# A change to a kernel

A Trainium2 kernel in raw Bass. Each change is traced through the code before it is run; then its result is given, and at the end why.

## The inputs

From the reference program:

~~~python
D_MODEL = 1024
BATCH = 1
SEQ = 256
DEPTH = 1
HEAD_DIM = 64
A_HEADS = 8
B_HEADS = 8
IDX_HEADS = 8
IDX_DIM = 64
DILATED_PATTERNS = ((128, 1), (512, 4), (2048, 16))
TOPK_MAX = 256
D_A = A_HEADS * HEAD_DIM
D_B = B_HEADS * HEAD_DIM
D_FF = ((8 * D_MODEL + 767) // 768) * 256
ROPE_THETA = 10000.0
RMS_EPS = 1e-6
BLOCK = 128
ATTN_SCALE = HEAD_DIM ** -0.5
IDX_SCALE = (IDX_DIM ** -0.5) * (IDX_HEADS ** -0.5)
IN_SPLITS = (D_A, D_A, D_A, D_B, HEAD_DIM, HEAD_DIM, IDX_HEADS * IDX_DIM, IDX_DIM, IDX_HEADS, D_MODEL, D_MODEL)
IN_OFFSETS = tuple(int(o) for o in np.cumsum(IN_SPLITS)[:-1])
D_IN = int(sum(IN_SPLITS))
MIX_WIDTH = D_MODEL
N_HEADS = (MIX_WIDTH // 2) // HEAD_DIM
N_KV_HEADS = 2
ATTN_WIDTH = N_HEADS * HEAD_DIM
KV_WIDTH = N_KV_HEADS * HEAD_DIM
CONV_CH = MIX_WIDTH - ATTN_WIDTH
CONV_GROUPS = CONV_CH // HEAD_DIM
CONV_W = 31
IN_WIDTH = ATTN_WIDTH + 2 * KV_WIDTH + 2 * CONV_CH
Q_BLOCK = 128
GRID_W = 64
ROPE_AXIS_DIM = HEAD_DIM // 2
def setup_inputs(seed=0):
    out = dict(first_inputs(seed))
    for name, value in second_inputs(seed + 1).items():
        if name != "x":
            out[name + "_2"] = value
    return out
def setup_inputs(seed=0):
    import zlib
    import numpy as np
    out = dict(_drawn_inputs(seed))
    spreads = {}
    factors = {'norm1_g_2': 3.384,
     'q_norm_g_2': 8.0,
     'k_norm_g_2': 8.0,
     'conv_b_2': 15.24,
     'conv_ln_g_2': 13.416,
     'conv_ln_b_2': 24.819,
     'norm2_g_2': 10.3,
     'final_g_2': 8.218}
    for name, (base, spread) in spreads.items():
        noise = np.random.default_rng([zlib.crc32(name.encode()), seed]).standard_normal(out[name].shape)
        drawn = base * np.exp(spread * noise) if base else spread * noise
        out[name] = __import__('jax').numpy.asarray(drawn.astype(out[name].dtype))
    for name, factor in factors.items():
        out[name] = (out[name] * factor).astype(out[name].dtype)
    return out
~~~

## The kernel

This version passes the check below. Parts that the changes do not touch are left out, as marked.

~~~python
from contextlib import ExitStack
import numpy as np
import concourse.bass as bass
from concourse import mybir
F32 = mybir.dt.float32
F32R = mybir.dt.float32r
U32 = mybir.dt.uint32
ALU = mybir.AluOpType
ACT = mybir.ActivationFunctionType
AX_X = mybir.AxisListType.X
P = 128
T = 256
TT = T // P
D = 1024
KD = D // P
HD = 64
NH = 8
FF = 2816
KF = FF // P
# ... lines 20 to 32 left out
NGATE = 2 * KD
# ... lines 34 to 44 left out
GRANULES = (["qi0", "qi1", "small", "qb0", "qb1", "qa0", "qa1", "ka0", "ka1", "va0", "va1"]
            + [f"gate{f}" for f in range(NGATE // 2)] + [f"up{u}" for u in range(KD // 2)]
            + [f"wo{q}" for q in range(4)]
            + [f"{n}{j}" for j in range(KF // 2) for n in ("ffg", "ffu")] + [f"dn{j}" for j in range(KF // 2)]
# ... lines 49 to 60 left out
        return first + 2 * (i % 2), i // 2
    return first + 2 * (i // 2), i % 2
PARTIAL = (["qi0", "qb0", "qa0", "ka0", "va0", "wo0", "wo2"] + [f"dn{j}" for j in range(KF // 2 - 1)]
           + ["q20", "wp1", "wp0"])
READ_BY = {"qi1": ("qi", 1), "small": ("small", 1), "qb1": ("qb", 1), "qa1": ("qa", 1), "ka1": ("ka", 1),
           "va1": ("va", 1), "wo1": ("out", 1, 0), "wo3": ("out", 1, 1), f"dn{KF // 2 - 1}": ("down", 1, 1),
# ... lines 67 to 73 stand in the diff
BRIDGE = {0: (0, 4, 4), 1: (0, 9, 5), 2: (0, 15, 5), 3: (8, 7, 5), "mean": 4}
SMALL = 3 * HD + NH
C_ID, C_COS, C_SIN, C_ACOS, C_ASIN = 0, 128, 256, 384, 512
C_MEAN, C_IOTA, C_LOGC, C_CAUSAL = 640, 768, 784, 784 + 512
NCONST = 784 + 1024
G_NORM, G_QK, G_TAP, G_CONV, G_KEYS = 0, 32, 160, 160 + CC * TAPS, 160 + CC * TAPS + 3 * CC
# ... lines 80 to 109 left out
class Psum:
# ... lines 111 to 113 left out
        self.at, self.order, self.uses, self.turn = {}, [], [0] * 8, dict.fromkeys(self.POOLS, 0)
        self.started = 0
    def plan(self, pool, name, bank=None):
        if bank is None:
            bank = self.POOLS[pool][self.turn[pool] % len(self.POOLS[pool])]
            self.turn[pool] += 1
        self.at[name] = (bank, self.uses[bank])
        self.order.append(name)
        self.uses[bank] += 1
    def bank(self, name):
        return self.banks[self.at[name][0]]
    def start(self, pe, name, freed=None):
        assert self.order[self.started] == name, (self.order[self.started], name)
        self.started += 1
        b, n = self.at[name]
        if freed:
            pe.wait_ge(*freed)
        elif n:
            pe.wait_ge(self.emptied[b], n)
        return self.banks[b]
    def fill(self, ins, name):
        ins.then_inc(self.filled[self.at[name][0]], 1)
    def full(self, eng, name):
        b, n = self.at[name]
        eng.wait_ge(self.filled[b], n + 1)
        return self.banks[b]
    def empty(self, ins, name, uses=1):
        ins.then_inc(self.emptied[self.at[name][0]], uses)
    def copied(self, eng, name):
        b, n = self.at[name]
        eng.wait_ge(self.emptied[b], n + 1)
# ... lines 145 to 169 left out
def plan_psum(ps):
# ... lines 171 to 219 left out
    attention("B")
    for c in range(KD):
        ps.plan("D", ("up", c))
    for half in range(2):
        for t in range(TT):
# ... lines 225 to 233 stand in the diff
            ps.plan(None, ("down", t, half), bank=(4, 5, 0, 1)[n])
    for t in range(TT):
        for half in range(2):
            ps.plan(None, ("norm", 2, t, half), bank=((3, 6), (2, 4))[t][half])
    for c in range(2):
# ... lines 239 to 273 left out
def kernel_body(nc, x_in, stream, consts_in, params_in, norm_final, norm2_g, final_g,
                           peer_u, peer_v, out):
    with ExitStack() as ctx:
        def sb(name, shape, dt=F32):
            return ctx.enter_context(nc.sbuf_tensor(name, shape, dt))
        def sem(name):
            return ctx.enter_context(nc.semaphore(name))
        slab = sb("slab", [P, SLAB])
        base = slab_base(nc, slab)
        def at(name, col, shape, dt=F32):
            assert col + int(np.prod(shape[1:])) <= SLAB, name
            return nc.alloc_sbuf_tensor_at(name, shape, dt, offset=base + 4 * col)
# ... lines 286 to 289 left out
        w_hi = [at(f"w_hi{r}", col, [P, GRAIN], F32R) for r, col in enumerate(hi_cols)]
        w_lo = [at(f"w_lo{r}", col, [P, GRAIN], F32R) for r, col in enumerate(lo_cols)]
        def parts_slot(n):
            return RING if n == NSPLIT - 1 else n % RING
        gates = at("gates", m0, [P, NGATE, T])
        q0 = m0 + NGATE * T
        qT = {n: at(f"qT_{n}", q0 + i * D, [P, 4, T]) for i, n in enumerate(("qi", "qb", "qa", "ka"))}
        qT["q2"] = qT["qi"]
        kT = at("kT", q0 + 4 * D, [P, 2, T])
        va = at("va", q0 + 4 * D + 512, [P, TT, 512])
# ... lines 300 to 305 stand in the diff
        conv_a = at("conv_a", m0 + 1144, [P, CC, T])
        conv_b = at("conv_b", m0 + 1144 + D, [P, CC, T])
        rstd_c = at("rstd_c", m0 + 1144 + 2 * D, [P, 2, T])
        n1 = (q0 + 4 * D - (m0 + KF * T)) // P
        tap_diag1 = at("tap_diag1", m0 + KF * T, [P, n1, P])
        tap_diag2 = at("tap_diag2", q0 + 4 * D + 512, [P, PE_TAPS - n1, P])
        tap_diag = [tap_diag1[:, i, :] for i in range(n1)] + [tap_diag2[:, i, :] for i in range(PE_TAPS - n1)]
        assert PE_TAPS - n1 <= 8
        ff_hi = at("ff_hi", m0, [P, KF, T], F32R)
        x0 = m0 + 12 * D
        wp = [parts_slot(GRANULES.index(f"wp{q}")) for q in range(4)]
        late_cols = [x0 + 6 * D, m0, m0 + 2 * D]
        w0 = x0 + 10 * D
        halves_of_late = {3: (w0 + D, w0 + 3 * D), 4: (x0 + 3 * D, w0 + 6 * D + 512)}
        half_query = {h: [at(f"raw_late{h}_{i}", col, [P, GRAIN // 2]) for i, col in enumerate(cols)] for h, cols in halves_of_late.items()}
        query_w = {h: raw[(NSPLIT + h) % RING] for h in range(RING)}
        query_w |= {5 + i: at(f"raw_late{5 + i}", col, [P, GRAIN]) for i, col in enumerate(late_cols)}
# ... lines 323 to 327 left out
        u_rows = [at(f"u_row{i}", col, [P, D]) for i, col in enumerate(u_cols)]
        v_rows = [at(f"v_row{i}", col, [P, D]) for i, col in enumerate(v_cols)]
        assert RING == 3 and len(set(u_cols + v_cols)) == 4 * BATCHES
        assert r0 + 2048 + 128 + 256 <= x0
        X = at("residual", x0, [P, TT, D])
        xs = at("normed_tokens", x0 + 2 * D, [P, TT, D])
        gain3 = xs[:, 0, :]
        merged_hi = at("merged_hi", x0 + 2 * D, [P, KD, T], F32R)
        diag = at("diag", x0 + 2 * D, [P, ETOP, P])
# ... lines 337 to 342 stand in the diff
        E_sb = at("E_sb", w0 + D, [P, 2, 512])
        PT = at("PT", w0 + 2 * D, [P, 2, 512])
        merged_lo = at("merged_lo", w0, [P, KD, T], F32R)
        relu = at("relu", w0 + 3 * D, [P, 2, 512])
        score = at("score", w0 + 4 * D, [P, TT, T])
        selected = at("selected", w0 + 4 * D + 512, [P, TT, T])
# ... lines 349 to 351 left out
        ff_lo = at("ff_lo", w0, [P, KF, T], F32R)
# ... lines 353 to 355 left out
        full = at("full", w0 + 5 * D + 512, [P, 4, 512])
# ... lines 357 to 368 left out
        flag, spare = little[:, 0:1], little[:, 1:9]
# ... lines 370 to 400 left out
        def table(at, t, n=HD):
# ... lines 402 to 410 left out
        ps = Psum(banks, filled, emptied)
# ... lines 412 to 432 left out
        gate_done = sem("gate_done")
        part_read = sem("part_read")
        high_done = sem("high_done")
        split_done = sem("split_done")
        dve_split = sem("low_part_on_vector_done")
# ... lines 438 to 443 stand in the diff
        act_step = sem("act_step")
        dve_step = sem("dve_step")
        head_sq_done = sem("head_sq_done")
        head_var_done = sem("head_var_done")
        head_root_done = sem("head_root_done")
# ... lines 449 to 483 left out
        def first_tap(eng, acc, c):
            return eng.tensor_scalar(acc, conv_in[:, c, 0:T], tap_weight(0, c),
                                     params[:, G_CONV + c:G_CONV + c + 1], ALU.mult, ALU.add)
        def next_tap(eng, out_ap, acc, tap, c):
            return eng.scalar_tensor_tensor(out_ap, conv_in[:, c, tap:tap + T], tap_weight(tap, c), acc, ALU.mult, ALU.add)
        def rows_of(rows, m):
            return rows[2 * m:2 * m + 2]
        def was_read(eng, n):
            name = GRANULES[n]
            if name in READ_BY:
                ps.full(eng, READ_BY[name])
# ... lines 495 to 498 left out
        def _(sp):
# ... lines 500 to 515 left out
            def load_query(h):
                if h in half_query:
                    for half, home in enumerate(half_query[h]):
# ... lines 519 to 539 left out
            for half in range(2):
                cols = slice(half * 512, (half + 1) * 512)
                sp.wait_ge(fout_done, half + 1)
                sp.dma_start(out[0:P, cols], X[:, 0, cols]).then_inc(out_done, 16)
            for half in (1, 0):
                cols = slice(half * 512, (half + 1) * 512)
# ... lines 546 to 549 left out
        def _(pe):
            mm = nc.tensor.matmul
            parts_read = [0]
            def mm3(out_ap, left, right, first, last, resumed=False):
                mm(out_ap, left[0], right[0], start=first, stop=False, skip_group_check=resumed)
                mm(out_ap, left[0], right[1], start=False, stop=False, skip_group_check=resumed)
                return mm(out_ap, left[1], right[0], start=False, stop=last, skip_group_check=resumed)
# ... lines 557 to 566 left out
            def granule(name, k):
                low_part(name)
                return parts_of(name, k)
            def cut(pair, *index):
                return [x[index] for x in pair]
# ... lines 572 to 575 left out
            hT = (hT_hi, hT_lo)
            yT = (yT_hi, yT_lo)
            everything = slice(None)
            def keep_warm(n, bank=y_bank):
                for _ in range(n):
                    mm(bank[:, 0:P], ident, ident, start=True, stop=True)
            def normed_turn(i):
                begin, between, end = BRIDGE[i]
                keep_warm(begin)
                for t, half in norm_pieces(i):
# ... lines 586 to 593 left out
                    ps.fill(ins, name)
                keep_warm(end, banks[0] if i == 3 else y_bank)
            def halves_of(fresh):
                if fresh is None:
                    return [range(KD)]
                def wait(half):
                    for t in range(TT):
                        ps.copied(pe, ("norm", fresh, t, half))
                    return range(4 * half, 4 * half + 4)
                return (wait(half) for half in range(2))
            def by_parts(name, ws, source, chunks, outs, shaped, first, last, by_tile=False):
                def high_products(t):
# ... lines 606 to 608 left out
                    for k, w in zip(chunks, ws[0]):
                        for x in source:
                            mm(out, x[:, k, t * P:(t + 1) * P], w, start=first and k == chunks[0] and x is source[0], stop=False)
                def low_products(t):
                    out = shaped(outs[t])
                    for k, w in zip(chunks, ws[1]):
                        ins = mm(out, source[0][:, k, t * P:(t + 1) * P], w, start=False, stop=last and k == chunks[-1])
# ... lines 616 to 631 left out
            def tokens(name, granules, source, tail=(), fresh=None, parts=None):
                opened = [(name, t) + tail for t in range(TT)]
                for half, gname in enumerate(granules):
                    if fresh is not None:
                        for t in range(TT):
                            ps.copied(pe, ("norm", fresh, t, half))
# ... lines 638 to 642 left out
                for t in range(TT):
                    ps.fill(done[t], (name, t) + tail)
            def narrow(name, gname, source, width):
                opened = [(name, t) for t in range(TT)]
                n = GRANULES.index(gname)
                ws = [[w[n % RING][:, k * width:k * width + T] for k in range(KD)] for w in (w_hi, w_lo)]
                done = by_parts(gname, ws, source, range(KD), opened, lambda out: ps.bank(out)[:, 0:T], True, True)
                for t in range(TT):
                    ps.fill(done[t], opened[t])
            def channels(bank, c, w, col, source, chunks, first=0, beside=False):
                for k in chunks:
                    ins = mm3(bank[:, c * T:(c + 1) * T], cut(w, everything, k - first, slice(col, col + P)),
                              cut(source, everything, k), k == first and not beside, k == chunks[-1],
                              beside or chunks[0] > first)
                return ins
            def pair(gname, name, fresh=None):
                w = granule(gname, KD)
                bank = ps.start(pe, name)
                for chunks in halves_of(fresh):
# ... lines 662 to 667 stand in the diff
                    ins = nc.tensor.transpose(bank[:, c * P:(c + 1) * P], source(c), ident)
                ps.fill(ins, name)
            def turn_queries(name, b, count, tiles=range(TT)):
                for t in tiles:
                    pe.wait_ge(rotated_done, count + t)
# ... lines 673 to 675 left out
            tokens("qi", ("qi0", "qi1"), hT, fresh=0)
# ... lines 677 to 683 left out
            def index_unit(n):
# ... lines 685 to 687 left out
                for i, h in enumerate(heads):
                    rows = slice(HD * (h % 2), HD * (h % 2) + HD)
                    ins = mm(bank[:, i * nk:(i + 1) * nk], qT["qi"][rows, h // 2, t * P:(t + 1) * P],
                             kT[rows, 0, 0:nk], start=True, stop=True)
                ps.fill(ins, ("index", n))
            for t in range(TT):
                ps.copied(pe, ("turn", "qi", t))
            ps.copied(pe, ("turn", "k"))
# ... lines 696 to 703 left out
            def scores(kind, index, queries, key_of, s):
                _, t, j = units(kind)[s]
                nk = nkeys(kind, t) * P
                if kind == "G" and j == 0:
                    ps.copied(pe, ("turn", "q2", t))
                freed = (exp_done, 8 * index + s - 1) if kind == "G" and s >= 2 else None
                bank = ps.start(pe, ("scores",) + units(kind)[s], freed=freed)
                for i, h in enumerate(pair_of(j)):
                    rows = slice(HD * (h % 2), HD * (h % 2) + HD)
                    ins = mm(bank[:, i * nk:(i + 1) * nk], queries[rows, h // 2, t * P:(t + 1) * P],
                             key_of(h)[rows, 0:nk], start=True, stop=True)
                ps.fill(ins, ("scores",) + units(kind)[s])
            def attention(kind, index, queries, key_of, value_of, in_front_of_last_turn=None):
                todo = units(kind)
                for s in range(len(todo) + 2):
# ... lines 719 to 721 left out
                    if f is not None:
                        pair(f"gate{f}", ("gate", f))
# ... lines 724 to 737 left out
                    if s >= 2:
                        _, t, j = todo[s - 2]
                        nb = nkeys(kind, t)
                        ps.copied(pe, ("probs",) + todo[s - 2])
                        if j == 0 and 2 * index + t:
                            pe.wait_ge(y_emptied, 2 * index + t)
                        for i, h in enumerate(pair_of(j)):
                            for kb in range(nb):
                                ins = mm(y_bank[:, h * HD:(h + 1) * HD], PT[:, (s - 2) % 2, (i * nb + kb) * P:(i * nb + kb + 1) * P],
# ... lines 747 to 756 left out
            def mean_of_conv(half):
# ... lines 758 to 760 left out
                else:
                    pe.wait_ge(parts_added, 1)
                    ps.copied(pe, ("taps",))
                for c in range(2 * half, 2 * half + 2):
                    ins = mm(ps.bank(("mean",))[:, 0:T], mean_w, conv_a[:, c, :], start=c == 0, stop=c == CC - 1)
                if half == 1:
                    ps.fill(ins, ("mean",))
            def var_of_conv(t):
                bank = ps.start(pe, ("var", t))
                pe.wait_ge(square_done, t + 1)
                for c in range(CC):
                    ins = mm(bank[:, 0:P], mean_w, conv_b[:, c, t * P:(t + 1) * P], start=c == 0, stop=c == CC - 1)
                ps.fill(ins, ("var", t))
            def taps(steps):
                for i in steps:
                    if i == 0:
                        pe.wait_ge(tap_diag_done, 1)
                        ps.copied(pe, ("conv", 3))
                        ps.start(pe, ("taps",))
                    ins = mm(ps.bank(("taps",))[:, 0:T], tap_diag[i], conv_in[:, 3, TAPS - PE_TAPS + i:TAPS - PE_TAPS + i + T],
                             start=i == 0, stop=i == PE_TAPS - 1)
                    if i == PE_TAPS - 1:
                        ps.fill(ins, ("taps",))
# ... lines 784 to 786 left out
            for name in ("qa", "ka"):
                for t in range(TT):
                    ps.copied(pe, ("turn", name, t))
            for t in range(TT):
                ps.copied(pe, ("va", t))
            for t in range(TT):
                ps.copied(pe, ("turn", "qb", t))
# ... lines 794 to 796 left out
            for c in range(KD):
                w = granule(f"up{c // 2}", KD)
                bank = ps.start(pe, ("up", c))
                for i in range(2):
                    if c == 0:
                        for t in range(TT):
                            ps.copied(pe, ("y", "AB"[i], t))
                    part = [x[:, 4 * i:4 * i + 4, :] for x in w]
                    ins = channels(bank, i, part, (c % 2) * P, yT, range(4 * i, 4 * i + 4), 4 * i)
                ps.fill(ins, ("up", c))
            def merged_half(half):
                for c in range(4 * half, 4 * half + 4):
                    ps.copied(pe, ("up", c))
            for half in range(2):
                tokens("out", (f"wo{2 * half}", f"wo{2 * half + 1}"), (merged_hi, merged_lo), tail=(half,),
# ... lines 812 to 819 stand in the diff
                for i in range(2):
                    k = 2 * j + i
                    ins = mm3(bank[:, :], cut((ff_hi, ff_lo), everything, k, slice(t * P, (t + 1) * P)),
                              cut(w, everything, i, slice(half * 512, (half + 1) * 512)), k == 0, k == KF - 1)
                return ins
            def down_granule(j):
                low_part(f"dn{j}")
                pe.wait_ge(ff_done, j + 1)
            last = KF // 2 - 1
# ... lines 829 to 835 left out
            for half in range(2):
# ... lines 837 to 839 left out
                ps.fill(down_part(last, 0, half), ("down", 0, half))
# ... lines 841 to 843 left out
            for half in range(2):
                ps.fill(down_part(last, 1, half), ("down", 1, half))
            normed_turn(2)
            for c in range(2):
                pair(f"conv{c}", ("conv", c), fresh=None if c else 2)
            narrow("kv2", "kv", hT, T)
            tokens("q2", ("q20", "q21"), hT)
            for c in range(2, CC):
                pair(f"conv{c}", ("conv", c))
# ... lines 853 to 855 left out
            ps.copied(pe, ("turn", "k2"))
            attention("G", 2, qT["q2"], lambda h: kT[:, h // 4, :], lambda kb, h: v2[:, kb, (h // 4) * HD:(h // 4 + 1) * HD])
            def out_products(q, t, *parts):
# ... lines 859 to 861 left out
                for part in parts:
                    w = w_parts[part == "low weights"]
                    y = yT_lo if part == "low tokens" else yT_hi
                    for k in range(4):
                        ins = mm(acc, y[:, 4 * (q // 2) + k, t * P:(t + 1) * P], w[:, k], start=first and part == "high" and k == 0,
                                 stop=last and part == "low tokens" and k == 3)
                return ins
            def high_tokens(q, t):
                high_part(f"wp{q}")
                out_products(q, t, "high")
                low_part(f"wp{q}")
                return out_products(q, t, "low weights")
            def turn_of_out(t, half):
                ps.copied(pe, ("out2", t, half))
# ... lines 876 to 880 left out
                ps.fill(ins, name)
            def query_weights(h):
# ... lines 883 to 886 left out
                if h in half_query:
                    parts = [home[:, :].rearrange("p (k n) -> p k n", k=KD // 2) for home in half_query[h]]
                    return lambda k, cols: parts[k // 4][:, k % 4, cols]
                whole = query_w[h][:, :].rearrange("p (k n) -> p k n", k=KD)
                return lambda k, cols: whole[:, k, cols]
            def query_of_tile(h, t, fresh=False, between=None):
# ... lines 893 to 895 left out
                for half in range(2):
                    if fresh:
                        ps.copied(pe, ("norm", 3, t, half))
                    for c in range(2):
                        if between and half == 0 and c == 1:
                            between()
                        for k in range(4 * half, 4 * half + 4):
                            ins = mm(bank[:, c * P:(c + 1) * P], w(k, slice(c * P, (c + 1) * P)), hT_whole[:, k, t * P:(t + 1) * P],
                                     start=c == 0 and k == 0, stop=k == KD - 1, skip_group_check=True)
                ps.fill(ins, name)
            def query_of_head(h):
                w = query_weights(h)
                bank = ps.start(pe, ("query", h))
                for c in range(2):
                    for k in range(KD):
                        ins = mm(bank[:, c * T:(c + 1) * T], w(k, slice(c * P, (c + 1) * P)), hT_whole[:, k, :], start=k == 0, stop=k == KD - 1)
                ps.fill(ins, ("query", h))
            def score_tile(bank, h, t, at):
                for i in range(2):
                    ins = mm(bank[:, at + i * NKEY:at + (i + 1) * NKEY], query[:, h % 2, i, t * P:(t + 1) * P], keysT[:, i, :],
                             start=True, stop=True)
                return ins
            def tile_scores(h, t, freed=None):
                ps.copied(pe, ("query", h, t))
                ps.fill(score_tile(ps.start(pe, ("match", h, t), freed=freed), h, t, 0), ("match", h, t))
            def head_scores(h):
                ps.copied(pe, ("query", h))
# ... lines 923 to 925 left out
                ps.fill(ins, ("match", h))
            ps.copied(pe, ("y", "G", 0))
            for q in range(2):
                ps.start(pe, ("out2", 0, q))
                high_tokens(q, 0)
                out_products(q, 0, "low tokens")
# ... lines 932 to 934 left out
            ps.fill(out_products(2, 0, "low tokens"), ("out2", 0, 0))
            high_tokens(3, 0)
            turn_of_out(0, 0)
            ps.fill(out_products(3, 0, "low tokens"), ("out2", 0, 1))
            query_of_tile(0, 0, fresh=True, between=lambda: turn_of_out(0, 1))
# ... lines 940 to 945 left out
            ps.copied(pe, ("y", "G", 1))
            for q in (1, 0):
                partly_read(f"wp{q}", out_products(q, 1, "low tokens"))
            pe.wait_ge(conv_out, 2)
            for q in (2, 3):
                high_tokens(q, 1)
                ps.fill(out_products(q, 1, "low tokens"), ("out2", 1, q % 2))
# ... lines 953 to 955 left out
            query_of_tile(0, 1, fresh=True)
# ... lines 957 to 1005 left out
        def _(act):
# ... lines 1007 to 1079 left out
            def high_of_norm(i, halves=range(2)):
                for piece, (t, half) in enumerate(norm_pieces(i)):
# ... lines 1082 to 1084 left out
                    activation(hT_hi[:, 4 * half:4 * half + 4, t * P:(t + 1) * P],
# ... lines 1086 to 1090 left out
            def copy_turned(name, out_ap, scale=1.0):
                bank = ps.full(act, name)
                ps.empty(activation(out_ap, bank[:, :].rearrange("p (c t) -> p c t", c=4), ACT.Copy, scale=scale), name)
            def index_relu(n):
# ... lines 1095 to 1097 left out
                ps.empty(activation(relu[:, n % 2, :], bank[:, :], ACT.Relu), ("index", n))
            def attention(kind, index, base):
                todo = units(kind)
                for s in range(len(todo) + 1):
                    if s < len(todo):
# ... lines 1103 to 1107 left out
                        for i, h in enumerate(pair_of(j)):
# ... lines 1109 to 1123 left out
                    if f is not None:
                        prepare(f"gate{f}")
                        bank = ps.full(act, ("gate", f))
                        ps.empty(activation(gates[:, 2 * f:2 * f + 2, :], bank[:, :].rearrange("p (c t) -> p c t", c=2),
                                            ACT.Copy), ("gate", f))
                    if s >= 1:
# ... lines 1130 to 1134 left out
                        ps.empty(activation(PT[:, (s - 1) % 2, 0:n], bank[:, 0:n], ACT.Copy), name)
# ... lines 1136 to 1141 left out
            def squares_of_conv():
                for t in range(TT):
                    if t == 0:
                        act.wait_ge(center_done, 1)
                    else:
                        ps.copied(act, ("mean",))
                    mine = slice(t * P, (t + 1) * P)
                    activation(conv_b[:, :, mine], conv_a[:, :, mine], ACT.Square).then_inc(square_done, 1)
            def sigmoid_of_gates(half):
                for f in (4, 5) if half == 0 else (6, 7):
                    ps.copied(act, ("gate", f))
                part = gates[:, :, :].rearrange("p (g c) t -> p g (c t)", g=2)[:, :, half * 4 * T:(half + 1) * 4 * T]
                activation(part, part, ACT.Sigmoid).then_inc(gate_done, 1)
# ... lines 1155 to 1162 left out
            ps.empty(activation(kT[:, :, :].rearrange("p w t -> p (w t)"), ps.full(act, name)[:, :], ACT.Copy), name)
# ... lines 1164 to 1174 left out
            for t in range(TT):
                bank = ps.full(act, ("va", t))
                ps.empty(activation(va[:, t, :], bank[:, :], ACT.Copy), ("va", t))
# ... lines 1178 to 1183 left out
            for c in range(KD):
# ... lines 1185 to 1191 left out
            act.dma_start(final_gain, final_g).then_inc(final_done, 16)
            high_of_norm(1)
            def high_of_ff(j):
                act.wait_ge(ff_full, j + 1)
                activation(ff_hi[:, 2 * j:2 * j + 2, :], full[:, j % 4, :].rearrange("p (c t) -> p c t", c=2),
# ... lines 1197 to 1206 stand in the diff
            high_of_ff(KF // 2 - 1)
            prepare(f"dn{KF // 2 - 1}", 1)
            both_sums()
            high_of_norm(2)
            def gate_of_conv(c, ahead=RING - 1):
# ... lines 1212 to 1233 left out
            ps.empty(activation(kT[:, :, :].rearrange("p w t -> p (w t)"), ps.full(act, name)[:, :], ACT.Copy), name)
# ... lines 1235 to 1240 left out
            for t in range(TT):
                mine = slice(t * P, (t + 1) * P)
                ps.copied(act, ("var", t))
                activation(rstd_c[:, 1, mine], rstd_c[:, 0, mine], ACT.Sqrt).then_inc(lroot_done, 1)
            warm(ACT.Silu)
            for t in range(TT):
                mine = slice(t * P, (t + 1) * P)
                act.wait_ge(lnorm_done, t + 1)
                for c in range(CC):
                    ins = activation(conv_b[:, c, mine], conv_a[:, c, mine], ACT.Silu,
# ... lines 1251 to 1255 left out
            def sums_of_tile(t):
                n = TT * 4 + t
                for half in range(2):
                    ps.copied(act, ("out2", t, half))
# ... lines 1260 to 1263 left out
            def copy_query_tile(h, t):
                bank = ps.full(act, ("query", h, t))
                ps.empty(activation(query[:, h, :, t * P:(t + 1) * P], bank[:, 0:2 * P].rearrange("p (w t) -> p w t", w=2), ACT.Copy),
# ... lines 1267 to 1271 left out
            def copy_query(h):
                bank = ps.full(act, ("query", h))
                ps.full(act, ("match", h - 2) if h > 3 else ("match", h - 2, 1))
                ps.empty(activation(query[:, h % 2, :, :], bank[:, :].rearrange("p (w t) -> p w t", w=2), ACT.Copy), ("query", h))
# ... lines 1276 to 1336 left out
        def _(dve):
# ... lines 1338 to 1391 left out
            def residual(name, then=None, parts=None):
                for t, half in parts or halves_in_order(name):
                    bank = ps.full(dve, (name, t, half))
                    part = X[:, t, half * 512:(half + 1) * 512]
# ... lines 1396 to 1435 left out
            def index_sum(n):
# ... lines 1437 to 1439 left out
                for i, h in enumerate(heads):
                    part = relu[:, n % 2, i * nk:(i + 1) * nk]
# ... lines 1442 to 1475 left out
            def conv_taps(n):
                for tap, c in my_taps[:n]:
# ... lines 1478 to 1485 left out
                    if (tap, c) == (TAPS - 1, 1):
                        dve.wait_ge(dve_step, steps[0])
                        v.memset(flag[:, :], 0.0).then_inc(conv_done, 1)
                        dve.wait_ge(conv_done, 1)
                del my_taps[:n]
            def attention(kind, index, bias):
                todo = units(kind)
                for s in range(len(todo)):
# ... lines 1494 to 1499 left out
                    pair = negmax[:, index, t, pair_of(j)[0]:pair_of(j)[1] + 1:2]
                    if kind == "G":
                        v.tensor_reduce(pair, bank[:, 0:2 * nk].rearrange("p (h n) -> p h n", h=2), AX_X, ALU.max,
                                        negate=True).then_inc(max_done, 1)
                    else:
# ... lines 1505 to 1509 left out
                        ps.empty(v.scalar_tensor_tensor(scaled, bank[:, 0:2 * nk].rearrange("p (h n) -> p h n", h=2), SCALE,
                                                        row(bias(t)[:, 0:nk], 2, nk), ALU.mult, ALU.add), name)
                        ps.copied(dve, name)
                        v.tensor_reduce(pair, scaled, AX_X, ALU.max, negate=True).then_inc(max_done, 1)
# ... lines 1514 to 1537 left out
            def score_bank_read(unit):
# ... lines 1539 to 1541 left out
                ps.empty(v.memset(flag[:, :], 0.0), name, NH // 2)
                ps.copied(dve, name)
            def conv_end():
# ... lines 1545 to 1547 left out
                v.tensor_tensor(conv_a[:, 2, :], conv_a[:, 2, :], conv_p[:, :], ALU.add).then_inc(parts_added, 1)
                bank = ps.full(dve, ("taps",))
                ps.empty(v.tensor_tensor(conv_a[:, 3, :], conv_a[:, 3, :], bank[:, 0:T], ALU.add), ("taps",))
            def center_conv():
                bank = ps.full(dve, ("mean",))
                for t in range(TT):
                    mine = slice(t * P, (t + 1) * P)
# ... lines 1555 to 1557 left out
                    else:
                        ps.empty(ins, ("mean",))
            def low_of_y(kind, index, t):
                base = 4 if kind == "B" else 0
                where = (slice(None), slice(base, base + 4), slice(t * P, (t + 1) * P))
                dve.wait_ge(y_high, 2 * index + t + 1)
                ps.empty(v.tensor_tensor(yT_lo[where], ps.bank(("y", kind, t))[:, :].rearrange("p (c t) -> p c t", c=4),
# ... lines 1565 to 1576 left out
            def low_of_merged(c):
                dve.wait_ge(merged_high, c + 1)
                ps.empty(v.tensor_tensor(merged_lo[:, c, :], ps.bank(("up", c))[:, 0:T], merged_hi[:, c, :].bitcast(F32),
                                         ALU.subtract), ("up", c))
            for c in range(KD):
# ... lines 1582 to 1587 left out
                v.tensor_tensor(bank[:, 0:T], bank[:, 0:T], other, ALU.add).then_inc(merged_sum, 1)
                if c:
                    low_of_merged(c - 1)
            low_of_merged(KD - 1)
# ... lines 1592 to 1604 left out
                gain_of_norm(1, 1, t)
            for t in range(TT):
                low_of_norm(1, 1, t)
            def low_of_ff(j):
                dve.wait_ge(ff_high, j + 1)
                part = (slice(None), slice(2 * j, 2 * j + 2))
# ... lines 1611 to 1622 stand in the diff
            for t in range(TT):
                for w in range(2):
                    gain = params[:, G_QK + w * HD:G_QK + (w + 1) * HD]
                    v.tensor_tensor(turn_tab[:, t, 2 * w, :], table(C_ACOS, t), gain, ALU.mult)
                    four = lambda ap: ap.rearrange("p (g s w) -> p g s w", g=2, s=2)
# ... lines 1628 to 1635 left out
            for i in range(4):
                cols = slice(i * 512, (i + 1) * 512)
# ... lines 1638 to 1661 left out
            def head_norm(n, bank, heads):
                b = n % 2
                dve.wait_ge(head_sq_done, n + 1)
                settle(v.tensor_reduce(head_ss[:, b, 0:heads], relu[:, b, 0:heads * HD].rearrange("p (h w) -> p h w", w=HD), AX_X, ALU.add))
                v.tensor_scalar(head_var[:, b, 0:heads], head_ss[:, b, 0:heads], 1.0 / HD, EPS, ALU.mult, ALU.add).then_inc(head_var_done, 1)
# ... lines 1667 to 1683 left out
            def conv_input(c):
                bank = ps.full(dve, ("conv", c))
                dve.wait_ge(conv_sig, c + 1)
                ps.empty(v.tensor_tensor(conv_in[:, c, PAD:PAD + T], bank[:, 0:T], conv_b[:, c, :], ALU.mult), ("conv", c))
                ps.copied(dve, ("conv", c))
# ... lines 1689 to 1692 left out
            for t in range(TT):
# ... lines 1694 to 1697 left out
                ps.empty(ins, ("kv2", t))
                ps.copied(dve, ("kv2", t))
                a, b = tmp[:, 1, 0:P], tmp[:, 1, P:2 * P]
                axial(t, 2, 1, a, b)
                pair = lambda ap: ap.rearrange("p (h w) -> p h w", h=2).unsqueeze(2).broadcast_to([P, 2, 2, HD])
                v.tensor_tensor(rotated[:, 0, t, 0:2 * P].rearrange("p (h s w) -> p h s w", h=2, s=2), pair(a), pair(b),
                                ALU.add).then_inc(rotated_done, 1)
# ... lines 1705 to 1707 left out
            for t in range(TT):
                bank = ps.full(dve, ("q2", t))
                ins = head_norm(TT + t, bank, NH)
                ps.empty(ins, ("q2", t))
                ps.copied(dve, ("q2", t))
                axial(t, NH, 0, rotated[:, 1, t, :], tmp[:, 1, :])
                v.tensor_tensor(rotated[:, 1, t, :], rotated[:, 1, t, :], tmp[:, 1, :], ALU.add).then_inc(rotated_done, 1)
# ... lines 1715 to 1720 left out
            for t in range(TT):
                bank = ps.full(dve, ("var", t))
                ps.empty(v.tensor_scalar(rstd_c[:, 0, t * P:(t + 1) * P], bank[:, 0:P], EPS, None, ALU.add), ("var", t))
            def layer_norm(t):
                mine = slice(t * P, (t + 1) * P)
                dve.wait_ge(lroot_done, t + 1)
                settle(v.reciprocal(rstd_c[:, 0, mine], rstd_c[:, 1, mine]))
                if t:
                    ps.copied(dve, ("mean",))
                v.tensor_tensor(conv_a[:, :, mine], conv_a[:, :, mine], row(rstd_c[:, 0, mine], CC, P), ALU.mult).then_inc(lnorm_done, 1)
            def low_of_conv(t):
                mine = slice(t * P, (t + 1) * P)
# ... lines 1733 to 1739 left out
            def turned_gain(t, half):
# ... lines 1741 to 1743 left out
                ps.empty(v.tensor_tensor(hT_whole[:, 4 * half:4 * half + 4, t * P:(t + 1) * P],
# ... lines 1745 to 1757 left out
            def experts_of(cols, nth, ready):
# ... lines 1759 to 1767 left out
                v.scalar_tensor_tensor(expert[:, 0, cols], c_part[:, 0, cols], float(NKEY), c_part[:, 1, cols], ALU.mult,
                                       ALU.add).then_inc(ready, 1)
            def choose_eight():
# ... lines 1771 to 1777 left out
                v.scalar_tensor_tensor(expert[:, 0, 0:1], s_idx[:, 0, 0, 0:1], float(NKEY), s_idx[:, 0, 1, 0:1], ALU.mult,
                                       ALU.add).then_inc(best_expert, 1)
# ... lines 1780 to 1841 left out
            def name_experts(b):
                v.scalar_tensor_tensor(expert[:, b, :], c_part[:, 0, :], float(NKEY), c_part[:, 1, :], ALU.mult,
                                       ALU.add).then_inc(experts_ready, 1)
# ... lines 1845 to 1898 left out
            v.memset(flag[:, :], 0.0).then_inc(u_free, BATCHES)
# ... lines 1900 to 1979 left out
            for half in range(2):
                cols = slice(half * 512, (half + 1) * 512)
                dve.wait_ge(v_free, BATCHES * NH * TT - (BATCHES // 2 if half == 0 else 0))
                v.tensor_tensor(X[:, 1, cols], ps.bank(("mix", 1, half))[:, :], acc[:, cols], ALU.add).then_inc(mixed, 1)
# ... lines 1984 to 1993 left out
        def _(pool):
# ... lines 1995 to 2021 left out
            for tap in range(TAPS - POOL_TAPS, TAPS):
# ... lines 2023 to 2028 left out
                if not first:
                    pool.wait_ge(pool_step, done)
                    nc.gpsimd.tensor_tensor(conv_p[:, :], conv_p[:, :], conv_m[:, :], ALU.add).then_inc(pool_step, 1)
# ... lines 2032 to 2168 left out
~~~

## The check

Each version is built for the chip and then run in the instruction-level simulator with its race detector on. The run must end, and the outputs must be finite and agree with the reference within bounds. A version can fail by a data race, a semaphore race, a deadlock, NaN or inf, wrong values, a read of memory that it has not written, or a refusal by the build. The simulator fills memory that was never written with NaN and refuses most reads of bytes that still belong to an earlier tile.

## Change 1, to the kernel above

~~~diff
--- before.py
+++ after.py
@@ -67,7 +67,8 @@
            "kv": ("kv2", 1), "q21": ("q2", 1), "wp2": ("out2", 1, 0), "wp3": ("out2", 1, 1)}
 READ_BY |= {f"gate{f}": ("gate", f) for f in range(NGATE // 2)}
 READ_BY |= {f"up{u}": ("up", 2 * u + 1) for u in range(KD // 2)}
-READ_BY |= {f"{n}{j}": (n, j) for j in range(KF // 2) for n in ("ffg", "ffu")}
+READ_BY |= {f"{n}{j}": (n, j, 1) for j in range(KF // 2) for n in ("ffg", "ffu")}
+FF_BANKS = (0, 1, 2, 3, 6)
 READ_BY |= {f"conv{c}": ("conv", c) for c in range(CC)}
 LOW_ON_DVE = f"dn{KF // 2 - 1}"
 SLAB = 47 * D + 512
@@ -225,9 +226,9 @@
             ps.plan(None, ("out", t, half), bank=3 + t if half == 0 else t)
     ps.turn["D"] = 2
     norm(1)
-    for j in range(KF // 2):
-        ps.plan("D", ("ffg", j))
-        ps.plan("D", ("ffu", j))
+    chunks = [(name, j, c) for j in range(KF // 2) for name in ("ffg", "ffu") for c in range(2)]
+    for i, chunk in enumerate(chunks):
+        ps.plan(None, chunk, bank=FF_BANKS[i % len(FF_BANKS)])
     for t in range(TT):
         for half in range(2):
             n = t * 2 + half
@@ -300,6 +301,7 @@
         r0 = q0 + 4 * D + 512 + D
         rotated = at("rotated", r0, [P, 2, TT, 512])
         yT_lo = at("yT_lo", r0, [P, KD, T], F32R)
+        ff_up = at("ff_up", r0, [P, 512])
         vb = at("vb", r0 + 2048, [P, TT, HD])
         v2 = at("v2", r0 + 2048 + 128, [P, TT, 2 * HD])
         conv_in = at("conv_in", m0, [P, CC, T + 2 * PAD])
@@ -337,6 +339,7 @@
         hT_hi = at("hT_hi", x0 + 4 * D, [P, KD, T], F32R)
         hT_lo = at("hT_lo", x0 + 6 * D, [P, KD, T], F32R)
         yT_hi = at("yT_hi", x0 + 8 * D, [P, KD, T], F32R)
+        hT_both = at("hT_high_and_low", x0 + 4 * D, [P, 2, KD, T], F32R)
         hT_whole = at("hT_whole", x0 + 4 * D, [P, KD, T])
         hn = at("hn", x0 + 8 * D, [P, TT, D])
         S_sb = at("S_sb", w0, [P, 2, 512])
@@ -438,6 +441,8 @@
         ht_full = sem("ht_full")
         ht_high = sem("ht_high")
         y_high = sem("y_high")
+        gate_summed = sem("ff_gate_summed")
+        silu_done = sem("ff_silu_done")
         ff_full = sem("ff_full")
         ff_high = sem("ff_high")
         ff_done = sem("ff_done")
@@ -662,6 +667,18 @@
                     for c in range(2):
                         ins = channels(bank, c, w, c * P, hT, chunks, beside=c == 1)
                 ps.fill(ins, name)
+            def pair_of_ff(name, j, fresh=None):
+                w = granule(f"{name}{j}", KD)
+                for chunks in halves_of(fresh):
+                    for c in range(2):
+                        bank = ps.start(pe, (name, j, c)) if chunks[0] == 0 else ps.bank((name, j, c))
+                        for k in chunks:
+                            high, low = cut(w, everything, k, slice(c * P, c * P + P))
+                            mm(bank[:, :].rearrange("p (s t) -> p s t", s=2), high, hT_both[:, :, k, :], start=k == 0, stop=False,
+                               skip_group_check=True)
+                            ins = mm(bank[:, 0:T], low, hT_hi[:, k, :], start=False, stop=k == KD - 1, skip_group_check=True)
+                        if chunks[-1] == KD - 1:
+                            ps.fill(ins, (name, j, c))
             def turn(source, name, n):
                 bank = ps.start(pe, name)
                 for c in range(n):
@@ -812,8 +829,8 @@
                        parts=None if half else merged_half)
             normed_turn(1)
             for j in range(KF // 2):
-                pair(f"ffg{j}", ("ffg", j), fresh=None if j else 1)
-                pair(f"ffu{j}", ("ffu", j))
+                pair_of_ff("ffg", j, fresh=None if j else 1)
+                pair_of_ff("ffu", j)
             def down_part(j, t, half):
                 w = parts_of(f"dn{j}", 2)
                 bank = ps.start(pe, ("down", t, half)) if j == 0 else ps.bank(("down", t, half))
@@ -1197,10 +1214,8 @@
                            ACT.Copy).then_inc(ff_high, 1)
             for j in range(KF // 2):
                 prepare(f"ffg{j}")
-                bank = ps.full(act, ("ffg", j))
-                if j >= 4:
-                    act.wait_ge(ff_done, j - 3)
-                ps.empty(activation(full[:, j % 4, :], bank[:, :], ACT.Silu), ("ffg", j))
+                act.wait_ge(gate_summed, 2 * (j + 1))
+                activation(full[:, j % 4, :], full[:, j % 4, :], ACT.Silu).then_inc(silu_done, 1)
                 prepare(f"ffu{j}")
                 if j:
                     high_of_ff(j - 1)
@@ -1611,12 +1626,20 @@
                 v.tensor_tensor(ff_lo[part], full[:, j % 4, :].rearrange("p (c t) -> p c t", c=2),
                                 ff_hi[part].bitcast(F32), ALU.subtract).then_inc(ff_done, 1)
             for j in range(KF // 2):
-                bank = ps.full(dve, ("ffu", j))
-                ps.copied(dve, ("ffg", j))
                 part = full[:, j % 4, :]
-                ps.empty(v.tensor_tensor(part, part, bank[:, :], ALU.mult), ("ffu", j))
-                ps.copied(dve, ("ffu", j))
-                v.memset(flag[:, :], 0.0).then_inc(ff_full, 1)
+                def summed(name, c, to):
+                    bank = ps.full(dve, (name, j, c))
+                    return v.tensor_reduce(to[:, c * T:(c + 1) * T], bank[:, :].rearrange("p (s t) -> p t s", s=2), AX_X, ALU.add)
+                for c in range(2):
+                    ps.empty(summed("ffg", c, part), ("ffg", j, c))
+                    ps.copied(dve, ("ffg", j, c))
+                    v.memset(flag[:, :], 0.0).then_inc(gate_summed, 1)
+                for c in range(2):
+                    ps.empty(summed("ffu", c, ff_up), ("ffu", j, c))
+                ps.copied(dve, ("ffu", j, 0))
+                ps.copied(dve, ("ffu", j, 1))
+                dve.wait_ge(silu_done, j + 1)
+                v.tensor_tensor(part, part, ff_up[:, :], ALU.mult).then_inc(ff_full, 1)
                 if j:
                     low_of_ff(j - 1)
             low_of_ff(KF // 2 - 1)
~~~

### Trace

1. The hunks, in order.
- `READ_BY`: ffg/ffu granules count as read when `(n, j, 1)` is filled. New `FF_BANKS = (0, 1, 2, 3, 6)`.
- `plan_psum`: 44 uses `(name, j, c)`, use i on `FF_BANKS[i % 5]`, replacing 22 uses of pool "D".
- `ff_up` [P, 512] fp32 at `r0`, over `rotated` and `yT_lo`.
- `hT_both` [P, 2, KD, T] F32R at `x0 + 4*D`, over `hT_hi` and `hT_lo`.
- Semaphores `gate_summed`, `silu_done`.
- PE `pair_of_ff`: one bank per c, two matmuls per k.
- The PE loop calls it.
- ACT: in-place Silu on `full[:, j % 4, :]`; the wait on `ff_done` and the empty of ffg are removed.
- DVE: `tensor_reduce` from the banks into `full` and `ff_up`, then the multiply increments `ff_full`.

2. Layout of `hT_both`. `hT_hi` holds KD·T = 2048 columns = 2D from `x0+4D`; `hT_lo` starts at `x0+6D`. Index s=0 is the high part and s=1 the low part. `hT_both[:, :, k, :]` has 2×256 = 512 moving elements with a step of 2048 elements, and the output is 512 fp32, one bank. The bytes are written under the names `hT_hi` and `hT_lo` and read under the new name. Both are raw allocations at a fixed offset that live for the whole kernel, like `hT_whole` at the same column; the writes are ordered before the read by `ps.copied(pe, ("norm", fresh, t, half))`.

3. Accumulation. At k=0 `start=True` writes all 512 columns. By the Trainium skill, "PSUM — Partial Sum Buffer", this clears the bits of the bank and sets them on the written columns. The low matmul adds onto 0:256. Columns 0:256 sum high·hi + low·hi and columns 256:512 sum high·lo, the three terms of `mm3`. For j=0 with `fresh=1` the order is c=0 k 0..3 (bank 0), c=1 k 0..3 (bank 1), then k 4..7 on each. Each c has its own bank, so no start clears another group. `ps.start` order is (ffg,0,0), (ffg,0,1), (ffu,0,0), (ffu,0,1), which matches the plan, so the assert holds.

4. Fill and `READ_BY`. `(n, j, 1)` is filled by the last matmul reading that granule, also in the split j=0 case (c=1, k=7). The Trainium skill, "TensorE: Matmul & The Clock Gate", states that matmuls complete in program order, so this fill covers c=0. Could `was_read` in ACT `prepare` block? It waits on an earlier granule (RING = 3); the body of `prepare` is left out.

5. Bank rotation. j=0: banks 0,1,2,3. j=1: 6,0,1,2. j=10 (i = 40..43): 0,1,2,3. Each use gets one fill and one `ps.empty` by its reduce, so counts stay equal. i=5 (ffg,1,1) on bank 0 waits for the empty of (ffg,0,0), the first DVE reduce. The first use of each bank waits for `emptied[b] ≥ n` from earlier users. Does a bank serve an unplanned user? `keep_warm` writes `y_bank`, or `banks[0]` only for i == 3, and both are on PE in order. Which bank `y_bank` is, is left out; bank 6 is planned explicitly for `("norm", 2, 0, 1)`, and `start` guards it by count.

6. Later plans. "down" uses banks 4,5,0,1, and `start` on 0 and 1 waits for the empties of i=40 and 41. Removing 22 "D" plans shifts `turn["D"]` by 22 until it is next set. `POOLS` is left out. With a pool of size 2 nothing moves. The shift stays an open risk.

7. WAR on `full[:, j % 4]`, whose ACT wait `ff_done ≥ j-3` is gone. The writer is now the DVE reduce of trip j. The last readers of the slot are `high_of_ff(j-4)` (ACT) and `low_of_ff(j-4)` (DVE, in trip j-3). For j=4: `low_of_ff(0)` waits for `ff_high ≥ 1`, which closes the ACT read. Is the DVE read in `low_of_ff(0)` ordered before the reduce of trip 4? DVE never waits on `ff_done` in the printed lines. In trip 2, `ps.copied(dve, ("ffg", 2, 0))` waits for a reduce issued after `low_of_ff(0)`. The Trainium skill, "PSUM — Partial Sum Buffer", gives the VectorE queue as strict FIFO but does not state completion order for it. A second chain runs through PE: `down_granule` waits on `ff_done`, but down follows all FF pairs, so it does not help. The order rests on the same-engine wait on later instructions, two trips of them. The same slot is a same-engine write after read, not the read-after-write hazard.

8. Gate path. DVE reduces into `part[:, c*T:(c+1)*T]`, waits via `ps.copied`, then a memset increments `gate_summed`: 2 per trip. ACT waits for 2(j+1): 2, 12 at j=5, 22 at j=10. Increments come from DVE alone, and ACT waits for the exact total of the trip; the next increments follow `silu_done ≥ j+1`, so no other increment meets the wait. Silu increments `silu_done`, and DVE waits for j+1 before the multiply.

9. The `flag` memsets. Two writes of `flag` per trip: between them stands `ps.copied(dve, ("ffg", j, 1))`, a wait on a reduce issued after the first memset. The removed code had one memset per trip, separated by waits of the same kind. Here the separation is again such a self-wait on a later instruction.

10. `ff_up`. First write at trip 0 lands on `yT_lo` columns 0:512, read by the "up" matmuls. The reduce waits for the fill of (ffu,0,0), a later matmul, which closes it. Both reduces are awaited by `ps.copied` before the multiply reads. WAR: the multiply of trip j reads `ff_up`, and the reduce of trip j+1 overwrites it. `low_of_ff(j-1)` waits only for `ff_high ≥ j`, which follows multiply j-1. Between multiply j and that overwrite stand two `ps.copied(dve, ("ffg", j+1, c))` waits on later DVE instructions. A second chain exists: none from `ff_full` back to DVE before `low_of_ff(j)`. So it rests on those self-waits. Later, `rotated` writes over `r0` come after `low_of_ff(10)`, which waits for `ff_high ≥ 11`, after the last multiply.

11. Multiply to consumers. `ff_full` now sits on the multiply itself; ACT `high_of_ff(j)` waits for j+1, and `low_of_ff(j)` reads `full` after `ff_high ≥ j+1`, ordered through ACT.

12. Deadlock. ACT trip j: prepare ffg j, Silu j, prepare ffu j, `high_of_ff(j-1)`. DVE multiply j needs ffu j on PE, which needs ffu j prepared, at the latest after Silu j, which needs only the ffg reduces of trip j. `low_of_ff(j-1)` needs `high_of_ff(j-1)`, which needs multiply j-1, already done. PE (ffu,j,·) banks were last used in trip j-1 or j-2, emptied before DVE trip j. No cycle forms.

13. Legality. The reduce has one PSUM input with inner dim s (step 256), fp32 output in SBUF. Silu is SBUF to SBUF. No space grows, as both tensors alias.

14. Weighing. Values, counts and cross-engine orders close. The riskiest new access is the overwrite of `ff_up` in trip j+1 against the multiply of trip j, closed by `ps.copied(dve, ("ffg", j+1, c))` only if a wait on a later DVE instruction covers the earlier one. The shifted D turn and the aliased read are smaller risks. The forecast is a pass, with a data race the likeliest alternative.

Verdict before the run: it passes the check (chance of passing: 66 in 100).

### Result

The version read memory that it had not written, or went out of bounds.

~~~text
RuntimeError: Attempt to read data for sbuf tensor hT_high_and_low_125 (id: 83) accessed memory that's potentially conflicting with
  - hT_hi_122 (line 286, 
~~~

## Trying a fix

The message, cut inside its first listed tensor, refuses a read of `hT_high_and_low` because its bytes may still belong to `hT_hi`. Line 286 stands there with `hT_hi`. The activation in `high_of_norm` writes the bytes as `hT_hi`; `low_of_norm` likely writes those of `hT_lo`. `pair_of_ff` then reads `hT_both[:, :, k, :]`, a third allocation at `x0 + 4 * D` that nothing has written. Step 2 took equal addresses and `ps.copied` as enough, but `hT_whole` is likely written and read under one name. The line that adds `hT_both` set this off. A repair can give one owner to the 2 * KD * T = 4D columns, with both halves as views of it. Doing so at the allocation covers every writer and reader and keeps the 512-column product. `ff_up` is written and read under its own name.

~~~diff
--- before.py
+++ after.py
@@ -337,8 +337,7 @@
         merged_hi = at("merged_hi", x0 + 2 * D, [P, KD, T], F32R)
         diag = at("diag", x0 + 2 * D, [P, ETOP, P])
-        hT_hi = at("hT_hi", x0 + 4 * D, [P, KD, T], F32R)
-        hT_lo = at("hT_lo", x0 + 6 * D, [P, KD, T], F32R)
+        hT_both = at("hT_high_and_low", x0 + 4 * D, [P, 2, KD, T], F32R)
+        hT_hi, hT_lo = hT_both[:, 0, :, :], hT_both[:, 1, :, :]
         yT_hi = at("yT_hi", x0 + 8 * D, [P, KD, T], F32R)
-        hT_both = at("hT_high_and_low", x0 + 4 * D, [P, 2, KD, T], F32R)
         hT_whole = at("hT_whole", x0 + 4 * D, [P, KD, T])
         hn = at("hn", x0 + 8 * D, [P, TT, D])
~~~

Writers and readers of both halves now name one allocation, so the wide moving operand reads bytes that its own tensor holds. Addresses stay the same: the second half starts KD * T = 2D columns after the first. The new risk is a left-out line that needs a tensor where a view now stands. Faults hidden so far may show: the shifted turn of pool "D", or the DVE overwrites of `full` and `ff_up`. A pass is likelier. Chance of passing: 79 in 100.

The patched version passed the check.

The run confirms that views of one allocation satisfy the check; the patched version was not run on a chip. The patch quiets the check without moving an address or changing an instruction or a wait, and it keeps the 512-column product. That `low_of_norm` writes `hT_lo` was a guess at left-out lines. The passing run adds no order to the overwrites of `full` and `ff_up`. One owner for both halves is one repair and not the only one: separate products that read `hT_hi` and `hT_lo` under their own names, as in the removed calls, would avoid the refused read too.

## Why change 1 failed

The rule that decides the case is the simulator's, shown in the message: most reads through one tensor, this matmul's among them, are refused while their bytes still belong to another, however well the read is ordered. The removed `pair` calls read through `hT`, whose members were the written tensors themselves.

By the code only the checker objects: the same bytes are read behind the same `halves_of(fresh)` waits that guarded those calls (not run on a chip).

The trace in hindsight. Step 2 reached the place and dismissed the fault, with "raw allocations at a fixed offset that live for the whole kernel, like `hT_whole` at the same column". That precedent does not hold: `turned_gain` writes `hT_whole` under its own name, and the query matmuls read it behind `ps.copied(pe, ("norm", 3, t, half))`. Step 14 then ranked the aliased read among "smaller risks", though the refusal does not depend on the schedule.

Step 12 has a slip: the ffu uses i = 4j+2 and 4j+3 follow uses 4j−3 and 4j−2 on their banks, always trip j−1, never j−2. The same-engine overwrites of `full` and `ff_up` (steps 7 and 10) remain in the patched version; the detector did not report them, which settles nothing for the chip.

To carry over. When a change declares a new tensor over bytes that other tensors already hold, find a write under the new name that covers the bytes of each read and comes after the other tensors' writes to them; without one the simulator refuses most such reads, however well they are ordered. An existing alias is a precedent only if it too is read without a writer of its own.
